# A change to a kernel

A Trainium2 kernel in Tile for eight cores. Each change is traced through the code before it is run; then its result is given, and at the end why.

## The inputs

From the reference program:

~~~python
D_MODEL = 1024
BATCH = 1
SEQ = 1024
DEPTH = 1
D_CONV_A = D_MODEL
D_CONV_B = D_MODEL
K_SHORT = 3
K_CONF = 31
D_IN = 3 * D_CONV_A + 2 * D_CONV_B + 2 * D_MODEL
N_GROUPS = 4
EXPERTS_PER_GROUP = 8
N_EXPERTS = N_GROUPS * EXPERTS_PER_GROUP
TOP_K = 2
D_EXPERT = D_MODEL // 2
BLOCK_ROWS = 128
RMS_EPS = 1e-6
LN_EPS = 1e-5
kernel_name = "hybrid_shortconv_conformer_hmoe_block"
_drawn_inputs = setup_float32
def setup_float32(seed: int = 0) -> dict:
    key = jax.random.key(0)
    ks = jax.random.split(key, 24)
    D, L = D_MODEL, DEPTH
    def nrm(k, shape, scale):
        return jax.random.normal(k, shape, jnp.float32) * scale
    return {
        "x": nrm(ks[0], (BATCH, SEQ, D), 1.0),
        "c": nrm(ks[1], (BATCH, D), 1.0),
        "w_ada": nrm(ks[2], (L, D, 6 * D), 0.5 * D ** -0.5),
        "b_ada": nrm(ks[3], (L, 6 * D), 0.02),
        "g_norm1": 1.0 + nrm(ks[4], (L, D), 0.05),
        "w_in": nrm(ks[5], (L, D, D_IN), D ** -0.5),
        "conv_a": nrm(ks[6], (L, K_SHORT, D_CONV_A), K_SHORT ** -0.5),
        "w_a_out": nrm(ks[7], (L, D_CONV_A, D), D_CONV_A ** -0.5),
        "conv_b": nrm(ks[8], (L, K_CONF, D_CONV_B), K_CONF ** -0.5),
        "b_conv_b": nrm(ks[9], (L, D_CONV_B), 0.02),
        "ln_conv_g": 1.0 + nrm(ks[10], (L, D_CONV_B), 0.05),
        "ln_conv_b": nrm(ks[11], (L, D_CONV_B), 0.02),
        "w_b_out": nrm(ks[12], (L, D_CONV_B, D), D_CONV_B ** -0.5),
        "w_o": nrm(ks[13], (L, D, D), D ** -0.5),
        "g_norm2": 1.0 + nrm(ks[14], (L, D), 0.05),
        "w_router_g": nrm(ks[15], (L, D, N_GROUPS), D ** -0.5),
        "b_router_g": nrm(ks[16], (L, N_GROUPS), 0.01),
        "w_router_e": nrm(ks[17], (L, D, N_EXPERTS), D ** -0.5),
        "b_router_e": nrm(ks[18], (L, N_EXPERTS), 0.01),
        "w_gate": nrm(ks[19], (L, N_EXPERTS, D, D_EXPERT), D ** -0.5),
        "w_up": nrm(ks[20], (L, N_EXPERTS, D, D_EXPERT), D ** -0.5),
        "w_down": nrm(ks[21], (L, N_EXPERTS, D_EXPERT, D), D_EXPERT ** -0.5),
        "g_final": 1.0 + nrm(ks[22], (D,), 0.05),
    }
def setup_float32(seed=0):
    import zlib
    import numpy as np
    out = dict(_drawn_inputs(seed))
    spreads = {}
    factors = {'b_conv_b': 8.0,
     'ln_conv_g': 6.513,
     'ln_conv_b': 8.0,
     'g_norm2': 3.245,
     'b_router_g': 8.0,
     'b_router_e': 6.962}
    for name, (base, spread) in spreads.items():
        noise = np.random.default_rng([zlib.crc32(name.encode()), seed]).standard_normal(out[name].shape)
        drawn = base * np.exp(spread * noise) if base else spread * noise
        out[name] = __import__('jax').numpy.asarray(drawn.astype(out[name].dtype))
    for name, factor in factors.items():
        out[name] = (out[name] * factor).astype(out[name].dtype)
    return out
def setup_inputs():
    return {k: jnp.asarray(v).astype(jnp.bfloat16) for k, v in setup_float32(0).items()}
~~~

## The kernel

This version passes the check below. Parts that the changes do not touch are left out, as marked.

~~~python
from concourse import mybir
import concourse.bass as bass
from concourse import masks
from concourse.replica_groups import get_cc_xor_peer_info
BF = mybir.dt.bfloat16
F32 = mybir.dt.float32
F16 = mybir.dt.float16
U32 = mybir.dt.uint32
I32 = mybir.dt.int32
ALU = mybir.AluOpType
ACTF = mybir.ActivationFunctionType
RG = [list(range(8))]
ALL = ("core_a", "core_b", "hbm")
class Pinned:
    def __init__(self, tc, engine):
        self.tc, self.engine = tc, engine
    def __getattr__(self, name):
        call = getattr(self.engine, name)
        def pinned(*a, **k):
            ins = call(*a, **k)
            return ins if ins is None else self.tc.keep_in_program_order(ins)
        return pinned
def input_shard_spec():
    return {
        "conv_a": (None, None, ALL),
        "conv_b": (None, None, ALL),
        "b_conv_b": (None, ALL),
        "w_gate": (None, ALL, None, None),
        "w_up": (None, ALL, None, None),
        "w_down": (None, ALL, None, None),
    }
def kernel(tc, ins, outs):
    nc = tc.nc
    with nc.allow_non_contiguous_dma(reason="small vectors"):
        _body(tc, nc, ins, outs)
def _body(tc, nc, ins, outs):
    from contextlib import ExitStack
    es = ExitStack()
    with es:
        cst = es.enter_context(tc.tile_pool(name="cst", bufs=1))
        wp = es.enter_context(tc.tile_pool(name="wp", bufs=6))
        wk = es.enter_context(tc.tile_pool(name="wk", bufs=1))
        ps = es.enter_context(tc.tile_pool(name="ps", bufs=1, space=bass.MemoryType.PSUM))
        dr = es.enter_context(tc.tile_pool(name="dr", bufs=1, space=bass.MemoryType.DRAM))
        def big(name, dt=BF):
            return wp.tile([128, 8192], dt, name=name, tag="s16")
        def t2(name, shape, dt):
            return wk.tile(shape, dt, name=name, tag="t2", bufs=9)
        def t4(name, shape, dt=F32):
            return wk.tile(shape, dt, name=name, tag="t4", bufs=4)
        def t8(name, shape, dt):
            return wk.tile(shape, dt, name=name, tag="t8", bufs=3)
        def bank(dtype=F32):
            n = 512 if dtype == F32 else 1024
            return ps.tile([128, n], dtype, name="bank", tag="bank", bufs=8)
        V, A, T, G = (Pinned(tc, e) for e in (nc.vector, nc.scalar, nc.tensor, nc.gpsimd))
        queue = []
        def dep(a, b):
            tc.add_manual_dep(a.ins, b.ins.name, mybir.DependencyInfo(mybir.DependencyClass.Sync, mybir.DependencyReason.DATA),
                              reason="pace")
        def bulk(out, in_, window=4, after=None):
            d = nc.sync.dma_start(out=out, in_=in_)
            if after is not None:
                dep(d, after)
            if len(queue) >= window:
                dep(d, queue[-window])
            queue.append(d)
            return d
        ug = wk.tile([128, 1056], F16, name="ug")
        nc.vector.memset(ug[:], 0.0)
        def warm(n):
            p = bank()
            for _ in range(n):
                T.matmul(p[:], idb[:], ug[:, 0:512], start=True, stop=True)
        pid = nc.sync.partition_id()
        vecA = cst.tile([16, 128], BF, name="vecA")
# ... lines 77 to 80 left out
        for q in range(2):
            bulk(wada1[:, 4 * q:4 * q + 4, :], w_ada[:, 4 * q:4 * q + 4, bass.ds(pid * 256, 256)])
        bada1 = cst.tile([2, 256], BF, name="bada1")
        nc.vector.memset(bada1[:], 0.0)
        nc.sync.dma_start(out=bada1[0:1, :], in_=ins["b_ada"][:, bass.ds(pid * 256, 256)])
        xr_t = big("xr")
        xr = xr_t[:].rearrange("p (n d) -> p n d", n=8)
        x_v = ins["x"][0].rearrange("(n p) d -> p n d", p=128)
        for n in range(8):
            bulk(xr[:, n, :], x_v[:, n, :])
        B_, C_, X_, U_, V_, GA_, GB_ = range(7)
        win_t = big("win")
        win = win_t[:, 0:7168].rearrange("p (s k c) -> p s k c", k=8, s=7)
        w_in = ins["w_in"][0].rearrange("(k p) (s c) -> p s k c", p=128, s=7)
        cb = cst.tile([8, 512], BF, name="cb")
        nc.vector.memset(cb[:], 0.0)
        cva = cst.tile([20, 128], BF, name="cva")
        def load_win(s):
            bulk(win[:, s, :, :], w_in[:, s, :, bass.ds(pid * 128, 128)])
# ... lines 100 to 111 left out
        bada2 = cst.tile([1, 512], BF, name="bada2")
# ... lines 113 to 117 left out
        id32 = cst.tile([128, 128], F32, name="id32")
        idb = cst.tile([128, 128], BF, name="idb")
# ... lines 120 to 122 left out
        idh = cst.tile([8, 8], F16, name="idh")
        nc.vector.tensor_copy(idh[:], id32[0:8, 0:8])
        onesb = cst.tile([128, 128], BF, name="onesb")
        nc.vector.memset(onesb[:], 1.0)
        mhalf = cst.tile([128, 8], F32, name="mhalf")
        nc.vector.memset(mhalf[:], -0.5)
        ones1 = cst.tile([1, 2], BF, name="ones1")
        nc.vector.memset(ones1[:], 0.0)
        nc.vector.memset(ones1[:, 0:1], 1.0)
        dum = cst.tile([128, 2], F32, name="dum")
# ... lines 133 to 135 left out
        vTa = cst.tile([128, 16], F32, name="vTa")
        V.tensor_copy(vTa[:], pv[:, 0:16])
        g1T = vTa[:, 8:16]
        scf = cst.tile([128, 8], F32, name="scf")
        A.activation(scf[:], vTa[:, 0:8], ACTF.Silu)
        scb = cst.tile([128, 8, 2], F16, name="scb")
# ... lines 142 to 148 left out
        ss = cst.tile([128, 8], F32, name="ss")
        rst = cst.tile([128, 8], F32, name="rst")
        dgx = wk.tile([128, 8, 128], F16, name="dgx", tag="dgx")
        hT_t = big("hT", F16)
        hT = hT_t[:].rearrange("p (k t) -> p k t", k=8)
        def square(n, eng):
            junk = t2("junk", [128, 1024], BF)
            if eng is A:
                A.activation(junk[:], xr[:, n, :], ACTF.Square, accum_out=ss[:, n:n + 1])
            else:
                V.scalar_tensor_tensor(junk[:], xr[:, n, :], 1.0, xr[:, n, :], ALU.mult, ALU.mult, accum_out=ss[:, n:n + 1])
        def rst_of(a, b):
            V.tensor_scalar(rst[:, a:b], ss[:, a:b], 1.0 / 1024, 1e-6, ALU.mult, ALU.add)
            G.tensor_tensor(rst[:, a:b], rst[:, a:b], mhalf[:, a:b], ALU.pow)
        def dg_of(m, eng):
            if eng is A:
                A.activation(dgx[:, m, :], id32[:], ACTF.Copy, scale=rst[:, m:m + 1])
            else:
                V.tensor_scalar(dgx[:, m, :], id32[:], rst[:, m:m + 1], None, ALU.mult)
        square(0, A)
        mod1 = cst.tile([2, 256], F32, name="mod1")
        V.tensor_copy(mod1[:], pm[0:2, 0:256])
        modr = cst.tile([16, 256], F32, name="modr")
# ... lines 172 to 184 left out
        square(5, V)
        def xhat(hf, ns, ks, banks):
            for n in ns:
                for k, p in zip(ks, banks):
                    T.matmul(p[:, n * 128:(n + 1) * 128], xr[:, 4 * hf + n, k * 128:(k + 1) * 128], dgx[:, 4 * hf + n, :], start=True, stop=True)
        def modulate(hf, ks, banks):
            for k, p in zip(ks, banks):
                o = hT[:, k, hf * 512:(hf + 1) * 512]
                if k % 2 == 0:
                    V.tensor_scalar(o, p[:], A1[:, k:k + 1], modT[:, k:k + 1], ALU.mult, ALU.add)
                else:
                    A.activation(o, p[:], ACTF.Identity, bias=modT[:, k:k + 1], scale=A1[:, k:k + 1])
        first = [bank() for _ in range(6)]
# ... lines 198 to 201 left out
        mrow = cst.tile([128, 2, 8, 2], F32, name="mrow")
        V.tensor_copy(mrow[:].rearrange("p j r h -> p (j r h)"), pmT[:, 0:32])
        modT_ = cst.tile([128, 8, 2], F32, name="modT")
        V.tensor_tensor(modT_[:].rearrange("p r j -> p j r"), mrow[:, :, :, 0], mrow[:, :, :, 1], ALU.add)
        modT = modT_[:].rearrange("p r j -> p (r j)")
        A1 = cst.tile([128, 8], F32, name="A1")
# ... lines 208 to 216 left out
        xo = cst.tile([128, 1024], BF, name="xo")
        wa_t, wb_t, wo_t = big("wa"), big("wb"), big("wo")
        wa = wa_t[:].rearrange("p (k f) -> p k f", k=8)
        wb = wb_t[:].rearrange("p (k f) -> p k f", k=8)
        wo = wo_t[:].rearrange("p (k f) -> p k f", k=8)
        for t, nm in ((wa, "w_a_out"), (wb, "w_b_out"), (wo, "w_o")):
            v = ins[nm][0].rearrange("(k p) f -> p k f", p=128)
            for q in range(4):
                bulk(t[:, 2 * q:2 * q + 2, :], v[:, 2 * q:2 * q + 2, :])
        bulk(xo[:], ins["x"][0][bass.ds(pid * 128, 128), :])
        g2b = cst.tile([128, 1024], BF, name="g2b")
        bulk(g2b[:], ins["g_norm2"][:].to_broadcast([128, 1024]))
        wr = cst.tile([128, 8, 36], BF, name="wr")
        bulk(wr[:, :, 0:4], ins["w_router_g"][0].rearrange("(k p) f -> p k f", p=128))
        bulk(wr[:, :, 4:36], ins["w_router_e"][0].rearrange("(k p) f -> p k f", p=128))
        rb = cst.tile([128, 36], BF, name="rb")
        bulk(rb[:, 0:4], ins["b_router_g"][:].to_broadcast([128, 4]))
        bulk(rb[:, 4:36], ins["b_router_e"][:].to_broadcast([128, 32]))
        triu = cst.tile([128, 128], BF, name="triu")
        nc.gpsimd.affine_select(out=triu[:], in_=onesb[:], pattern=[[1, 128]], base=0, channel_multiplier=-1,
                                compare_op=ALU.is_gt, fill=0.0)
        iof = cst.tile([128, 128], F32, name="iof")
        nc.gpsimd.iota(iof[:], pattern=[[1, 128]], base=0, channel_multiplier=0, allow_small_or_imprecise_dtypes=True)
        thr = cst.tile([128, 8], F32, name="thr")
        nc.gpsimd.iota(thr[:], pattern=[[128, 8]], base=128, channel_multiplier=0, allow_small_or_imprecise_dtypes=True)
        iob = cst.tile([128, 128], BF, name="iob")
        nc.gpsimd.tensor_copy(iob[:], iof[:])
        tok = cst.tile([128, 8, 4], F32, name="tok")
        nc.gpsimd.iota(tok[:], pattern=[[128, 8], [0, 4]], base=0, channel_multiplier=1, allow_small_or_imprecise_dtypes=True)
        dump = cst.tile([128, 1], F32, name="dump")
        nc.gpsimd.iota(dump[:], pattern=[[1, 1]], base=1024, channel_multiplier=1, allow_small_or_imprecise_dtypes=True)
        wrf = cst.tile([128, 8, 36], F32, name="wrf")
        nc.gpsimd.tensor_copy(wrf[:], wr[:])
        vals = cst.tile([128, 8, 4, 3], F16, name="vals")
# ... lines 251 to 257 left out
        cvT = cst.tile([128, 52], F32, name="cvT")
        nc.vector.tensor_copy(cvT[:], pc[:, 0:52])
        lng, lnb = cvT[:, 36:44], cvT[:, 44:52]
        mask = cst.tile([128, 32], F32, name="mask")
# ... lines 262 to 265 left out
        Wd = cst.tile([128, 32, 32], BF, name="Wd")
        nc.vector.tensor_tensor(Wd[:], mask[:].unsqueeze(1).to_broadcast([128, 32, 32]),
                                cvT[:, 0:32].unsqueeze(2).to_broadcast([128, 32, 32]), ALU.mult)
        diag = cst.tile([128, 3, 128], BF, name="diag")
        for j in range(3):
            nc.vector.tensor_scalar(diag[:, j, :], idb[:], cvT[:, 32 + j:33 + j], None, ALU.mult)
        def zhalf(s, h, eng=nc.tensor):
            p = bank()
            for k in range(8):
                eng.matmul(p[:], win[:, s, k, :], hT[:, k, h * 512:(h + 1) * 512], start=(k == 0), stop=(k == 7))
            return p
# ... lines 277 to 279 left out
        pa = wk.tile([128, 1026], F16, name="pa")
        nc.vector.memset(pa[:], 0.0)
        snd1 = t4("snd1", [128, 8, 2, 128], F16)
        rcv1 = cst.tile([128, 8, 2, 128], F16, name="rcv1")
        def second_half():
            for q in range(2):
                ks = range(4 * q, 4 * q + 4)
                banks = [bank() for _ in ks]
                xhat(1, range(4), ks, banks)
                modulate(1, ks, banks)
# ... lines 290 to 312 left out
        mod2 = cst.tile([1, 512], F16, name="mod2")
        nc.vector.tensor_tensor(mod2[:], pm2[0:1, :], bada2[:], ALU.add)
        modr2 = cst.tile([8, 512], F16, name="modr2")
# ... lines 316 to 331 left out
        def a2a(dst, src):
            d = dst[:].rearrange("p r a t -> p r (a t)")
            s = src[:].rearrange("p r a t -> p r (a t)")
            with tc.collective(replica_groups=RG, shared_outs=[dst[:]], sems=1) as cc:
                inc = cc.remote_dma_broadcast_einops(d, s, remote_sem=cc.sems[0], rearrange="R p S f -> S p R f")
                cc.wait_inc(cc.sems[0], inc, acquire=[dst[:]])
# ... lines 338 to 340 left out
        def gate(i, h):
            z = zhalf((GA_, GB_)[i], h, T)
            A.activation(snd2[:, 4 * h:4 * h + 4, i, :], z[:].rearrange("p (s t) -> p s t", s=4), ACTF.Tanh, scale=0.5)
# ... lines 344 to 350 left out
        sh2T = cst.tile([128, 32], F16, name="sh2T")
# ... lines 352 to 357 left out
        cr = cst.tile([128, 36], F32, name="cr")
# ... lines 359 to 364 left out
        st = cst.tile([128, 4], F32, name="st")
# ... lines 366 to 370 left out
        ones32 = cst.tile([128, 128], F32, name="ones32")
# ... lines 372 to 376 left out
        part = dr.tile([1152, 1024], BF, name="part")
        zer = wk.tile([128, 1024], BF, name="zer", tag="dgx")
        nc.vector.memset(zer[:], 0.0)
        gu = [None] * 4
        dn = [None] * 4
        def load_gu(e, half, after=None):
            if half == 0:
                t = big("gu")
                gu[e] = [t[:, 4096 * i:4096 * (i + 1)].rearrange("p (k f) -> p k f", k=8) for i in range(2)]
            v = ins[("w_gate", "w_up")[half]][0, e].rearrange("(k p) f -> p k f", p=128)
            for q in range(4):
                bulk(gu[e][half][:, 2 * q:2 * q + 2, :], v[:, 2 * q:2 * q + 2, :], after=after if q == 0 else None)
        def load_dn(e, after=None):
            if e % 2 == 0:
                t = big("dn")
                dn[e:e + 2] = [t[:, 4096 * i:4096 * (i + 1)].rearrange("p (k f) -> p k f", k=4) for i in range(2)]
            v = ins["w_down"][0, e].rearrange("(k p) f -> p k f", p=128)
            for r in range(4):
                bulk(dn[e][:, r:r + 1, :], v[:, r:r + 1, :], after=after if r == 0 else None)
        load_gu(0, 0)
        load_gu(0, 1, usq_done)
# ... lines 398 to 404 left out
        ohs = cst.tile([8, 8, 128], F16, name="ohs")
        nc.vector.tensor_copy(ohs[:], id32[0:8, 0:8].unsqueeze(2).to_broadcast([8, 8, 128]))
        bm = t8("bm", [128, 3, 1024], F16)
        gt1, sh2, gt2 = bm[:, 0, :], bm[:, 1, :], bm[:, 2, :]
        A2 = cst.tile([128, 1024], F32, name="A2")
        def row(j):
            p = bank()
            T.matmul(p[:], ohs[:, j, :], modr2[:], start=True, stop=True)
            return p
        def row_copy(dst, j, scale=1.0):
            for h in range(2):
                A.activation(dst[:, h * 512:(h + 1) * 512], row(j + h)[:], ACTF.Copy, scale=scale)
# ... lines 417 to 450 left out
        x1 = cst.tile([128, 1024], F32, name="x1")
# ... lines 452 to 455 left out
        ss2 = cst.tile([128, 4], F32, name="ss2")
# ... lines 457 to 472 left out
        def rstd(dst, a, b):
            V.tensor_tensor(dst, a, b, ALU.add)
            V.tensor_scalar(dst, dst, 1.0 / 1024, 1e-6, ALU.mult, ALU.add)
            G.tensor_tensor(dst, dst, mhalf[:, 0:1], ALU.pow)
# ... lines 477 to 481 left out
        h2all = dr.tile([1024, 1024], BF, name="h2all")
        lg = cst.tile([128, 40], F32, name="lg")
        V.memset(lg[:], -1e30)
        V.scalar_tensor_tensor(lg[:, 0:4], pl[:, 0:4], ss2[:, 2:3], cr[:, 0:4], ALU.mult, ALU.add)
        le = cst.tile([128, 32], F32, name="le")
        V.scalar_tensor_tensor(le[:], pl[:, 4:36], ss2[:, 2:3], cr[:, 4:36], ALU.mult, ALU.add)
        gm = cst.tile([128, 8], F32, name="gm")
        gi = cst.tile([128, 8], U32, name="gi")
        V.max_with_indices(gm[:], gi[:], lg[:, 0:8])
        r_ = cst.tile([128, 16], F32, name="r_")
        V.tensor_copy(r_[:, 0:1], gi[:, 0:1])
        V.tensor_scalar(r_[:, 1:2], gm[:, 0:1], -1.0, None, ALU.mult)
        ex = cst.tile([128, 4], F32, name="ex")
        A.activation(ex[:], lg[:, 0:4], ACTF.Exp, bias=r_[:, 1:2], accum_out=r_[:, 2:3])
        pen = cst.tile([128, 4], F32, name="pen")
# ... lines 497 to 499 left out
        em = cst.tile([128, 8], F32, name="em")
        ei = cst.tile([128, 8], U32, name="ei")
# ... lines 502 to 509 left out
        w32 = cst.tile([128, 2, 32], F32, name="w32")
        V.tensor_scalar(w32[:, 0, :], iof[:, 0:32], r_[:, 4:5], r_[:, 9:10], ALU.is_equal, ALU.mult)
        V.tensor_scalar(w32[:, 1, :], iof[:, 0:32], r_[:, 5:6], r_[:, 10:11], ALU.is_equal, ALU.mult)
        ws = cst.tile([128, 8, 4], F32, name="ws")
        V.tensor_tensor(ws[:].rearrange("p s e -> p (s e)"), w32[:, 0, :], w32[:, 1, :], ALU.add)
        wl = cst.tile([128, 8, 4], F32, name="wl")
        with tc.collective(replica_groups=RG, shared_outs=[h2all[:], wl[:]], sems=2) as cc:
            inc0 = cc.remote_dma_broadcast_einops(h2all[:], h2b[:], remote_sem=cc.sems[0], repeat="R p f -> S (R p) f")
            inc1 = cc.remote_dma_broadcast_einops(wl[:], ws[:], remote_sem=cc.sems[1], rearrange="R p S e -> S p R e")
            cc.wait_inc(cc.sems[1], inc1, acquire=[wl[:]])
            cc.wait_inc(cc.sems[0], inc0, acquire=[h2all[:]])
        row_copy(gt2, 6)
        sel = cst.tile([128, 8, 4], BF, name="sel")
        got_wl = nc.vector.tensor_scalar(sel[:], wl[:], 0.0, None, ALU.is_gt)
        load_dn(0, got_wl)
        nsel = cst.tile([128, 32], F32, name="nsel")
        nc.vector.tensor_scalar(nsel[:], wl[:].rearrange("p r e -> p (r e)"), 0.0, 4096.0, ALU.is_le, ALU.mult)
        def ranks(flags, n, p):
            nc.tensor.matmul(p[:, 0:8 * n], triu[:], flags[:].rearrange("p r e -> p (r e)"), start=True, stop=False)
            for j in range(7):
                nc.tensor.matmul(p[:, n * (j + 1):8 * n], onesb[:], flags[:, j:j + 1, :].to_broadcast([128, 7 - j, n]), start=False, stop=(j == 6))
            return p
        prk = ranks(sel, 4, bank())
        pcnt = bank()
        for R in range(8):
            nc.tensor.matmul(pcnt[:, 0:4], onesb[:], sel[:, R, :], start=(R == 0), stop=(R == 7))
        rk = cst.tile([128, 8, 4], F32, name="rk")
        nc.vector.tensor_tensor(rk[:].rearrange("p r e -> p (r e)"), prk[:, 0:32], nsel[:], ALU.add)
        rkb = cst.tile([128, 8, 4], BF, name="rkb")
        nc.vector.tensor_copy(rkb[:], rk[:])
        nc.vector.scalar_tensor_tensor(vals[:, :, :, 1], tok[:], -1024.0, rk[:], ALU.add, ALU.subtract)
        nc.vector.tensor_copy(vals[:, :, :, 2], wl[:])
        over = cst.tile([128, 5], F32, name="over")
        V.tensor_scalar(over[:, 0:4], pcnt[:, 0:4], -128.0, 0.0, ALU.add, ALU.max)
        V.tensor_reduce(over[:, 4:5], over[:, 0:4], mybir.AxisListType.X, ALU.add)
        overi = cst.tile([128, 7], I32, name="overi")
        V.memset(overi[:, 5:6], 0)
        V.tensor_copy(overi[:, 0:5], over[:])
        V.tensor_scalar(overi[:, 6:7], over[:, 4:5], 0.0, None, ALU.is_equal)
        gix = cst.tile([128, 4], U32, name="gix")
        six = cst.tile([128, 4], U32, name="six")
        wsl = cst.tile([128, 4], F32, name="wsl")
        xe_t = t8("xe", [128, 4, 1024], BF)
        xes = [xe_t[:, e, :] for e in range(4)]
        def slots(rank, val, ix, xe, n, own=None):
            S, pix = own or (t2("S", [128, 8, 128], BF)[:], bank())
            V.tensor_tensor(S, iob[:].unsqueeze(1).to_broadcast([128, 8, 128]), rank.to_broadcast([128, 8, 128]), ALU.is_equal)
            for R in range(8):
                T.matmul(pix[:, 0:2 + n], S[:, R, :], val(R), start=(R == 0), stop=(R == 7))
            gi_, si_, w_ = ix
            A.copy(gi_, pix[:, 0:1])
            got = nc.gpsimd.indirect_dma_start(out=xe, out_offset=None, in_=h2all[:], in_offset=bass.IndirectOffsetOnAxis(ap=gi_, axis=0))
            A.activation(si_, pix[:, 1:2], ACTF.Identity, bias=dump[:, 0:1])
            A.copy(w_, pix[:, 2:2 + n])
            return got
        engines = [mybir.EngineType.PE, mybir.EngineType.DVE, mybir.EngineType.Activation, mybir.EngineType.Pool, mybir.EngineType.SP]
        for e in range(4):
            if e == 1:
                fits = nc.values_load(overi[0:1, 6:7], engines=engines, min_val=0, max_val=1)
            got = slots(rkb[:, :, e:e + 1], lambda R: vals[:, R, e, :], [t[:, e:e + 1] for t in (gix, six, wsl)], xes[e], 1)
            if e < 3:
                warm(2)
        load_gu(2, 1, got)
        load_dn(1)
        for h in range(2):
# ... lines 575 to 577 left out
        gfb = cst.tile([128, 1024], BF, name="gfb")
        bulk(gfb[:], ins["g_final"].rearrange("(o f) -> o f", o=1).to_broadcast([128, 1024]))
        XT = [t2("xeT", [128, 8, 128], BF) for _ in range(2)]
        SG = [t2("sg", [128, 512], F32) for _ in range(2)]
        HH = [t2("hh", [128, 4, 128], BF) for _ in range(2)]
        YY = [t2("Y", [128, 1024], BF) for _ in range(2)]
        PGU = [[bank(), bank()] for _ in range(2)]
        PY = [bank() for _ in range(3)]
        PF = bank(BF)
        def front(xe, xeT):
            for k in range(8):
                nc.tensor.transpose(PF[:, k * 128:(k + 1) * 128], xe[:, k * 128:(k + 1) * 128], idb[:])
            nc.scalar.copy(xeT, PF[:].rearrange("p (k t) -> p k t", k=8))
        def mid(e, xeT, banks, sg, hh):
            for p, w in zip(banks, gu[e]):
                for j in range(4):
                    c = slice(j * 128, (j + 1) * 128)
                    for k in range(8):
                        nc.tensor.matmul(p[:, c], w[:, k, c], xeT[:, k, :], start=(k == 0), stop=(k == 7))
            nc.scalar.activation(sg, banks[0][:], ACTF.Silu)
            nc.vector.tensor_tensor(hh, banks[1][:].rearrange("p (j t) -> p j t", j=4), sg.rearrange("p (j t) -> p j t", j=4), ALU.mult)
        def down(e, hhT, scale):
            for h in range(2):
                py = PY[turn[0] % 3]
                turn[0] += 1
                for k in range(4):
                    nc.tensor.matmul(py[:], hhT[:, k, :], dn[e][:, k, h * 512:(h + 1) * 512], start=(k == 0), stop=(k == 3))
                scale(py, slice(h * 512, (h + 1) * 512))
        turn = [0]
        def add_rows(Y, ix):
            nc.gpsimd.indirect_dma_start(out=part[:], out_offset=bass.IndirectOffsetOnAxis(ap=ix, axis=0),
                                         in_=Y, in_offset=None, compute_op=ALU.add)
        def first(e):
            front(xes[e], XT[e % 2][:])
        def main(e):
            mid(e, XT[e % 2][:], PGU[e % 2], SG[e % 2][:], HH[e % 2][:])
        def back(e):
            Y = YY[e % 2]
            down(e, HH[e % 2], lambda py, c: nc.vector.scalar_tensor_tensor(Y[:, c], py[:], wsl[:, e:e + 1], gt2[:, c], ALU.mult, ALU.mult))
            add_rows(Y[:], six[:, e:e + 1])
        osel = cst.tile([128, 8, 4], F32, name="osel")
        oany = cst.tile([128, 8, 1], BF, name="oany")
        ork = cst.tile([128, 8, 1], F32, name="ork")
        orkb = cst.tile([128, 8, 1], BF, name="orkb")
        oval = cst.tile([128, 8, 6], F16, name="oval")
        oix, osix = cst.tile([128, 1], U32, name="oix"), cst.tile([128, 1], U32, name="osix")
        ow = cst.tile([128, 4], F32, name="ow")
        ocnt = cst.tile([128, 10], F32, name="ocnt")
        o8 = t8("o8", [128, 4, 1024], BF)
        oxe, oY = o8[:, 0, :], o8[:, 1, :]
        oS, oxeT = (o8[:, i, :].rearrange("p (k t) -> p k t", k=8) for i in (2, 3))
        o4 = t4("o4", [128, 1024])
        osg = o4[:, 0:512]
        ohh = t2("ohh", [128, 4, 128], BF)
        oacc = t4("oacc", [128, 1024])
        def over_slots():
            nc.vector.tensor_copy(orkb[:], ork[:])
            nc.vector.scalar_tensor_tensor(oval[:, :, 1:2], tok[:, :, 0:1], -1024.0, ork[:], ALU.add, ALU.subtract)
            slots(orkb[:], lambda R: oval[:, R, :], [oix[:], osix[:], ow[:]], oxe, 4, (oS, PY[1]))
        def over_expert(e, between=lambda: None):
            mid(e, oxeT, PGU[(e + 1) % 2], osg, ohh[:])
            between()
            down(e, ohh, lambda py, c: nc.vector.scalar_tensor_tensor(oacc[:, c], py[:], ow[:, e:e + 1], oacc[:, c], ALU.mult, ALU.add))
        def over_rows():
            nc.vector.tensor_tensor(oY, oacc[:], gt2[:], ALU.mult)
            add_rows(oY, osix[:])
        def has_over(e):
            return nc.values_load(overi[0:1, e:e + 1], engines=engines[:4], min_val=0, max_val=1024) > 0
        for t in [HH[1], ohh, o8]:
            nc.vector.memset(t[:, 0, 0:1], 0.0)
        for t in [SG[1], *YY, o4, oacc]:
            nc.vector.memset(t[:, 0:1], 0.0)
        for t in [*PGU[1], *PY]:
            nc.tensor.matmul(t[:], idb[:], ug[:, 0:512], start=True, stop=True)
        first(0)
        first(1)
        main(0)
        with tc.If(fits) as cmp:
            for e in range(1, 4):
                if e < 3:
                    first(e + 1)
                main(e)
                back(e - 1)
            back(3)
        with cmp.Else():
            nc.vector.tensor_scalar(osel[:], rk[:], 2048.0, None, ALU.is_lt)
            nc.vector.scalar_tensor_tensor(osel[:], rk[:], 128.0, osel[:], ALU.is_ge, ALU.mult)
            nc.vector.tensor_reduce(oany[:], osel[:], mybir.AxisListType.X, ALU.max)
            nc.vector.tensor_copy(oval[:, :, 0:1], tok[:, :, 0:1])
            nc.vector.tensor_tensor(oval[:, :, 2:6], osel[:], wl[:], ALU.mult)
            nc.vector.memset(oacc[:], 0.0)
            ranks(oany, 1, PY[0])
            for R in range(8):
                nc.tensor.matmul(PY[0][:, 8:9], onesb[:], oany[:, R, :], start=(R == 0), stop=(R == 7))
            nc.vector.tensor_scalar(ork[:], oany[:], -8192.0, 8192.0, ALU.mult, ALU.add)
            nc.vector.tensor_tensor(ork[:, :, 0], ork[:, :, 0], PY[0][:, 0:8], ALU.add)
            nc.vector.tensor_scalar(ocnt[:, 0:8], thr[:], PY[0][:, 8:9], None, ALU.is_lt)
            nc.vector.tensor_reduce(ocnt[:, 8:9], ocnt[:, 0:8], mybir.AxisListType.X, ALU.add)
            nc.vector.tensor_copy(overi[:, 5:6], ocnt[:, 8:9])
            over_slots()
            main(1)
            front(oxe, oxeT)
            for e in range(4):
                if e == 2:
                    main(2)
                step = (lambda: back(0), lambda: first(2), lambda: back(1), lambda: first(3))[e]
                with tc.If(has_over(e)) as cmp1:
                    over_expert(e, step)
                with cmp1.Else():
                    step()
            over_rows()
            main(3)
            back(2)
            back(3)
            more = nc.values_load(overi[0:1, 5:6], engines=engines, min_val=0, max_val=8)
            with tc.If(more > 0):
                with tc.For_i(0, more, 1):
                    nc.vector.tensor_scalar(ork[:], ork[:], -128.0, None, ALU.add)
                    over_slots()
                    front(oxe, oxeT)
                    nc.vector.memset(oacc[:], 0.0)
                    for e in range(4):
                        with tc.If(has_over(e)):
                            over_expert(e)
                    over_rows()
        warm(30)
        mrc_t = big("mrc")
        mrc = mrc_t[:].rearrange("p (q r f) -> p q r f", q=4, r=8)
        pieces = [mrc[:, q] for q in range(4)]
        with tc.collective(replica_groups=RG, shared_outs=pieces, sems=4) as cc:
            for q in range(4):
                inc = cc.remote_dma_broadcast_einops(pieces[q], part[0:1024, q * 256:(q + 1) * 256], remote_sem=cc.sems[q],
# ... lines 710 to 714 left out
        ss3 = cst.tile([128, 8], F32, name="ss3")
# ... lines 716 to 726 left out
        G.tensor_tensor(ss3[:, 5:6], ss3[:, 4:5], mhalf[:, 0:1], ALU.pow)
        ob = t2("ob", [128, 4, 256], BF)
        oall_t = big("oall")
        oall = oall_t[:].rearrange("p (q r d) -> p q r d", q=4, r=8)
        o_v = outs[0][0].rearrange("(r p) (q d) -> p q r d", p=128, q=4)
        for q in range(4):
            c = slice(q * 256, (q + 1) * 256)
            if q % 2 == 0:
                V.tensor_scalar(ob[:, q, :], xg[:, c], ss3[:, 5:6], None, ALU.mult)
# ... lines 736 to 754 left out
~~~

## The check

Each version is built for the chip and then run in the instruction-level simulator with its race detector on. The run must end, and the outputs must be finite and agree with the reference within bounds. A version can fail by a data race, a semaphore race, a deadlock, NaN or inf, wrong values, a read of memory that it has not written, or a refusal by the build. The simulator fills memory that was never written with NaN and refuses most reads of bytes that still belong to an earlier tile. Tile gives a tile its slot at its first write; tiles of one tag take their slots in the order in which the code first writes them, while other ready work may be reordered; a deadlock over slots is found when the kernel is built.

## Change 1, to the kernel above

~~~diff
--- before.py
+++ after.py
@@ -38,12 +38,14 @@
     es = ExitStack()
     with es:
         cst = es.enter_context(tc.tile_pool(name="cst", bufs=1))
-        wp = es.enter_context(tc.tile_pool(name="wp", bufs=6))
+        wp = es.enter_context(tc.tile_pool(name="wp", bufs=1))
         wk = es.enter_context(tc.tile_pool(name="wk", bufs=1))
         ps = es.enter_context(tc.tile_pool(name="ps", bufs=1, space=bass.MemoryType.PSUM))
         dr = es.enter_context(tc.tile_pool(name="dr", bufs=1, space=bass.MemoryType.DRAM))
-        def big(name, dt=BF):
-            return wp.tile([128, 8192], dt, name=name, tag="s16")
+        arena = wp.tile([128, 6, 8192], BF, name="arena")
+        def big(slot, dt=BF):
+            a = arena[:, slot, :]
+            return a if dt == BF else a.bitcast(dt)
         def t2(name, shape, dt):
             return wk.tile(shape, dt, name=name, tag="t2", bufs=9)
         def t4(name, shape, dt=F32):
@@ -83,13 +85,13 @@
         bada1 = cst.tile([2, 256], BF, name="bada1")
         nc.vector.memset(bada1[:], 0.0)
         nc.sync.dma_start(out=bada1[0:1, :], in_=ins["b_ada"][:, bass.ds(pid * 256, 256)])
-        xr_t = big("xr")
-        xr = xr_t[:].rearrange("p (n d) -> p n d", n=8)
+        xr_t = big(0)
+        xr = xr_t.rearrange("p (n d) -> p n d", n=8)
         x_v = ins["x"][0].rearrange("(n p) d -> p n d", p=128)
         for n in range(8):
             bulk(xr[:, n, :], x_v[:, n, :])
         B_, C_, X_, U_, V_, GA_, GB_ = range(7)
-        win_t = big("win")
+        win_t = big(1)
         win = win_t[:, 0:7168].rearrange("p (s k c) -> p s k c", k=8, s=7)
         w_in = ins["w_in"][0].rearrange("(k p) (s c) -> p s k c", p=128, s=7)
         cb = cst.tile([8, 512], BF, name="cb")
@@ -149,8 +151,8 @@
         ss = cst.tile([128, 8], F32, name="ss")
         rst = cst.tile([128, 8], F32, name="rst")
         dgx = wk.tile([128, 8, 128], F16, name="dgx", tag="dgx")
-        hT_t = big("hT", F16)
-        hT = hT_t[:].rearrange("p (k t) -> p k t", k=8)
+        hT_t = big(2, F16)
+        hT = hT_t.rearrange("p (k t) -> p k t", k=8)
         def square(n, eng):
             junk = t2("junk", [128, 1024], BF)
             if eng is A:
@@ -215,10 +217,10 @@
         for m in range(4, 8):
             dg_of(m, (A, V)[m % 2])
         xo = cst.tile([128, 1024], BF, name="xo")
-        wa_t, wb_t, wo_t = big("wa"), big("wb"), big("wo")
-        wa = wa_t[:].rearrange("p (k f) -> p k f", k=8)
-        wb = wb_t[:].rearrange("p (k f) -> p k f", k=8)
-        wo = wo_t[:].rearrange("p (k f) -> p k f", k=8)
+        wa_t, wb_t, wo_t = big(3), big(4), big(5)
+        wa = wa_t.rearrange("p (k f) -> p k f", k=8)
+        wb = wb_t.rearrange("p (k f) -> p k f", k=8)
+        wo = wo_t.rearrange("p (k f) -> p k f", k=8)
         for t, nm in ((wa, "w_a_out"), (wb, "w_b_out"), (wo, "w_o")):
             v = ins[nm][0].rearrange("(k p) f -> p k f", p=128)
             for q in range(4):
@@ -238,7 +240,7 @@
         iof = cst.tile([128, 128], F32, name="iof")
         nc.gpsimd.iota(iof[:], pattern=[[1, 128]], base=0, channel_multiplier=0, allow_small_or_imprecise_dtypes=True)
         thr = cst.tile([128, 8], F32, name="thr")
-        nc.gpsimd.iota(thr[:], pattern=[[128, 8]], base=128, channel_multiplier=0, allow_small_or_imprecise_dtypes=True)
+        nc.gpsimd.iota(thr[:], pattern=[[128, 8]], base=0, channel_multiplier=0, allow_small_or_imprecise_dtypes=True)
         iob = cst.tile([128, 128], BF, name="iob")
         nc.gpsimd.tensor_copy(iob[:], iof[:])
         tok = cst.tile([128, 8, 4], F32, name="tok")
@@ -381,14 +383,14 @@
         dn = [None] * 4
         def load_gu(e, half, after=None):
             if half == 0:
-                t = big("gu")
+                t = big(e)
                 gu[e] = [t[:, 4096 * i:4096 * (i + 1)].rearrange("p (k f) -> p k f", k=8) for i in range(2)]
             v = ins[("w_gate", "w_up")[half]][0, e].rearrange("(k p) f -> p k f", p=128)
             for q in range(4):
                 bulk(gu[e][half][:, 2 * q:2 * q + 2, :], v[:, 2 * q:2 * q + 2, :], after=after if q == 0 else None)
         def load_dn(e, after=None):
             if e % 2 == 0:
-                t = big("dn")
+                t = big(4 + e // 2)
                 dn[e:e + 2] = [t[:, 4096 * i:4096 * (i + 1)].rearrange("p (k f) -> p k f", k=4) for i in range(2)]
             v = ins["w_down"][0, e].rearrange("(k p) f -> p k f", p=128)
             for r in range(4):
@@ -524,12 +526,13 @@
         load_dn(0, got_wl)
         nsel = cst.tile([128, 32], F32, name="nsel")
         nc.vector.tensor_scalar(nsel[:], wl[:].rearrange("p r e -> p (r e)"), 0.0, 4096.0, ALU.is_le, ALU.mult)
-        def ranks(flags, n, p):
+        def ranks(flags, n):
+            p = bank()
             nc.tensor.matmul(p[:, 0:8 * n], triu[:], flags[:].rearrange("p r e -> p (r e)"), start=True, stop=False)
             for j in range(7):
                 nc.tensor.matmul(p[:, n * (j + 1):8 * n], onesb[:], flags[:, j:j + 1, :].to_broadcast([128, 7 - j, n]), start=False, stop=(j == 6))
             return p
-        prk = ranks(sel, 4, bank())
+        prk = ranks(sel, 4)
         pcnt = bank()
         for R in range(8):
             nc.tensor.matmul(pcnt[:, 0:4], onesb[:], sel[:, R, :], start=(R == 0), stop=(R == 7))
@@ -539,34 +542,35 @@
         nc.vector.tensor_copy(rkb[:], rk[:])
         nc.vector.scalar_tensor_tensor(vals[:, :, :, 1], tok[:], -1024.0, rk[:], ALU.add, ALU.subtract)
         nc.vector.tensor_copy(vals[:, :, :, 2], wl[:])
-        over = cst.tile([128, 5], F32, name="over")
-        V.tensor_scalar(over[:, 0:4], pcnt[:, 0:4], -128.0, 0.0, ALU.add, ALU.max)
-        V.tensor_reduce(over[:, 4:5], over[:, 0:4], mybir.AxisListType.X, ALU.add)
-        overi = cst.tile([128, 7], I32, name="overi")
-        V.memset(overi[:, 5:6], 0)
-        V.tensor_copy(overi[:, 0:5], over[:])
-        V.tensor_scalar(overi[:, 6:7], over[:, 4:5], 0.0, None, ALU.is_equal)
+        over = cst.tile([128, 8], F32, name="over")
+        nc.vector.memset(over[:], -1e9)
+        V.tensor_scalar(over[:, 0:4], pcnt[:, 0:4], -128.0, None, ALU.add)
+        ocnt = cst.tile([128, 33], F32, name="ocnt")
+        V.tensor_tensor(ocnt[:, 0:32].rearrange("p (e i) -> p e i", e=4), over[:, 0:4].unsqueeze(2).to_broadcast([128, 4, 8]),
+                        thr[:].unsqueeze(1).to_broadcast([128, 4, 8]), ALU.is_gt)
+        V.tensor_reduce(ocnt[:, 32:33], ocnt[:, 0:32], mybir.AxisListType.X, ALU.add)
+        overi = cst.tile([128, 2], I32, name="overi")
+        V.tensor_copy(overi[:, 0:1], ocnt[:, 32:33])
         gix = cst.tile([128, 4], U32, name="gix")
         six = cst.tile([128, 4], U32, name="six")
         wsl = cst.tile([128, 4], F32, name="wsl")
         xe_t = t8("xe", [128, 4, 1024], BF)
         xes = [xe_t[:, e, :] for e in range(4)]
-        def slots(rank, val, ix, xe, n, own=None):
-            S, pix = own or (t2("S", [128, 8, 128], BF)[:], bank())
-            V.tensor_tensor(S, iob[:].unsqueeze(1).to_broadcast([128, 8, 128]), rank.to_broadcast([128, 8, 128]), ALU.is_equal)
+        def slots(rank, val, ix, xe, between=lambda: None):
+            S, pix = t2("S", [128, 8, 128], BF), bank()
+            V.tensor_tensor(S[:], iob[:].unsqueeze(1).to_broadcast([128, 8, 128]), rank.to_broadcast([128, 8, 128]), ALU.is_equal)
+            between()
             for R in range(8):
-                T.matmul(pix[:, 0:2 + n], S[:, R, :], val(R), start=(R == 0), stop=(R == 7))
+                T.matmul(pix[:, 0:3], S[:, R, :], val(R), start=(R == 0), stop=(R == 7))
             gi_, si_, w_ = ix
             A.copy(gi_, pix[:, 0:1])
             got = nc.gpsimd.indirect_dma_start(out=xe, out_offset=None, in_=h2all[:], in_offset=bass.IndirectOffsetOnAxis(ap=gi_, axis=0))
             A.activation(si_, pix[:, 1:2], ACTF.Identity, bias=dump[:, 0:1])
-            A.copy(w_, pix[:, 2:2 + n])
+            A.copy(w_, pix[:, 2:3])
             return got
         engines = [mybir.EngineType.PE, mybir.EngineType.DVE, mybir.EngineType.Activation, mybir.EngineType.Pool, mybir.EngineType.SP]
         for e in range(4):
-            if e == 1:
-                fits = nc.values_load(overi[0:1, 6:7], engines=engines, min_val=0, max_val=1)
-            got = slots(rkb[:, :, e:e + 1], lambda R: vals[:, R, e, :], [t[:, e:e + 1] for t in (gix, six, wsl)], xes[e], 1)
+            got = slots(rkb[:, :, e:e + 1], lambda R: vals[:, R, e, :], [t[:, e:e + 1] for t in (gix, six, wsl)], xes[e])
             if e < 3:
                 warm(2)
         load_gu(2, 1, got)
@@ -578,131 +582,99 @@
         gfb = cst.tile([128, 1024], BF, name="gfb")
         bulk(gfb[:], ins["g_final"].rearrange("(o f) -> o f", o=1).to_broadcast([128, 1024]))
         XT = [t2("xeT", [128, 8, 128], BF) for _ in range(2)]
-        SG = [t2("sg", [128, 512], F32) for _ in range(2)]
-        HH = [t2("hh", [128, 4, 128], BF) for _ in range(2)]
-        YY = [t2("Y", [128, 1024], BF) for _ in range(2)]
-        PGU = [[bank(), bank()] for _ in range(2)]
-        PY = [bank() for _ in range(3)]
-        PF = bank(BF)
         def front(xe, xeT):
+            p = bank(BF)
             for k in range(8):
-                nc.tensor.transpose(PF[:, k * 128:(k + 1) * 128], xe[:, k * 128:(k + 1) * 128], idb[:])
-            nc.scalar.copy(xeT, PF[:].rearrange("p (k t) -> p k t", k=8))
-        def mid(e, xeT, banks, sg, hh):
-            for p, w in zip(banks, gu[e]):
+                T.transpose(p[:, k * 128:(k + 1) * 128], xe[:, k * 128:(k + 1) * 128], idb[:])
+            A.copy(xeT[:], p[:].rearrange("p (k t) -> p k t", k=8))
+        def mid(w, xeT):
+            pg, pu = bank(), bank()
+            for half, p in enumerate((pg, pu)):
                 for j in range(4):
-                    c = slice(j * 128, (j + 1) * 128)
                     for k in range(8):
-                        nc.tensor.matmul(p[:, c], w[:, k, c], xeT[:, k, :], start=(k == 0), stop=(k == 7))
-            nc.scalar.activation(sg, banks[0][:], ACTF.Silu)
-            nc.vector.tensor_tensor(hh, banks[1][:].rearrange("p (j t) -> p j t", j=4), sg.rearrange("p (j t) -> p j t", j=4), ALU.mult)
-        def down(e, hhT, scale):
+                        T.matmul(p[:, j * 128:(j + 1) * 128], w(half, k, j), xeT[:, k, :], start=(k == 0), stop=(k == 7))
+            sg = t2("sg", [128, 512], F32)
+            A.activation(sg[:], pg[:], ACTF.Silu)
+            hh = t2("hh", [128, 4, 128], BF)
+            V.tensor_tensor(hh[:], pu[:].rearrange("p (j t) -> p j t", j=4), sg[:].rearrange("p (j t) -> p j t", j=4), ALU.mult)
+            return hh
+        def back(w, hh, weight, ix):
+            Y = t2("Y", [128, 1024], BF)
             for h in range(2):
-                py = PY[turn[0] % 3]
-                turn[0] += 1
+                c = slice(h * 512, (h + 1) * 512)
+                py = bank()
                 for k in range(4):
-                    nc.tensor.matmul(py[:], hhT[:, k, :], dn[e][:, k, h * 512:(h + 1) * 512], start=(k == 0), stop=(k == 3))
-                scale(py, slice(h * 512, (h + 1) * 512))
-        turn = [0]
-        def add_rows(Y, ix):
+                    T.matmul(py[:], hh[:, k, :], w(k, c), start=(k == 0), stop=(k == 3))
+                V.scalar_tensor_tensor(Y[:, c], py[:], weight, gt2[:, c], ALU.mult, ALU.mult)
             nc.gpsimd.indirect_dma_start(out=part[:], out_offset=bass.IndirectOffsetOnAxis(ap=ix, axis=0),
-                                         in_=Y, in_offset=None, compute_op=ALU.add)
-        def first(e):
-            front(xes[e], XT[e % 2][:])
+                                         in_=Y[:], in_offset=None, compute_op=ALU.add)
+        rk2 = cst.tile([128, 8, 4], F32, name="rk2")
+        om = cst.tile([128, 8], F32, name="om")
+        oi = cst.tile([128, 8], U32, name="oi")
+        oh = cst.tile([128, 5], F32, name="oh")
+        orw = cst.tile([128, 2, 8, 4], F32, name="orw")
+        ors = cst.tile([128, 2, 8, 1], F32, name="ors")
+        orb = cst.tile([128, 8, 1], BF, name="orb")
+        oval = cst.tile([128, 8, 3], F16, name="oval")
+        oix, osix = cst.tile([128, 1], U32, name="oix"), cst.tile([128, 1], U32, name="osix")
+        ow = cst.tile([128, 1], F32, name="ow")
+        oxe = t2("oxe", [128, 1024], BF)
+        oxT = t2("oxT", [128, 8, 128], BF)
+        def over_slots(between=lambda: None):
+            V.max_with_indices(om[:], oi[:], over[:])
+            V.tensor_copy(oh[:, 4:5], oi[:, 0:1])
+            V.tensor_copy(overi[:, 1:2], oi[:, 0:1])
+            V.tensor_scalar(oh[:, 0:4], iof[:, 0:4], oh[:, 4:5], None, ALU.is_equal)
+            V.tensor_tensor(orw[:, 0], rk2[:], oh[:, 0:4].unsqueeze(1).to_broadcast([128, 8, 4]), ALU.mult)
+            V.tensor_tensor(orw[:, 1], wl[:], oh[:, 0:4].unsqueeze(1).to_broadcast([128, 8, 4]), ALU.mult)
+            V.tensor_reduce(ors[:], orw[:], mybir.AxisListType.X, ALU.add)
+            V.tensor_copy(orb[:], ors[:, 0])
+            V.scalar_tensor_tensor(oval[:, :, 1:2], tok[:, :, 0:1], -1024.0, ors[:, 0], ALU.add, ALU.subtract)
+            V.tensor_copy(oval[:, :, 2:3], ors[:, 1])
+            slots(orb[:], lambda R: oval[:, R, :], [oix[:], osix[:], ow[:]], oxe[:], between)
+            V.scalar_tensor_tensor(over[:, 0:4], oh[:, 0:4], -128.0, over[:, 0:4], ALU.mult, ALU.add)
+            V.scalar_tensor_tensor(rk2[:], oh[:, 0:4].unsqueeze(1).to_broadcast([128, 8, 4]), -128.0, rk2[:], ALU.mult, ALU.add)
+        def over_e():
+            return nc.values_load(overi[0:1, 1:2], engines=engines[:1], min_val=0, max_val=3)
+        def over_mid():
+            e = over_e()
+            return mid(lambda half, k, j: arena[:, bass.ds(e, 1), half * 4096 + k * 512 + j * 128:half * 4096 + k * 512 + j * 128 + 128].rearrange("p s f -> p (s f)"), oxT)
+        dnv = arena[:, 4:6, :].rearrange("p s (h k f) -> p (s h) k f", h=2, k=4)
+        def over_back(hh):
+            e = over_e()
+            back(lambda k, c: dnv[:, bass.ds(e, 1), k, c].rearrange("p s f -> p (s f)"), hh, ow[:], osix[:])
         def main(e):
-            mid(e, XT[e % 2][:], PGU[e % 2], SG[e % 2][:], HH[e % 2][:])
-        def back(e):
-            Y = YY[e % 2]
-            down(e, HH[e % 2], lambda py, c: nc.vector.scalar_tensor_tensor(Y[:, c], py[:], wsl[:, e:e + 1], gt2[:, c], ALU.mult, ALU.mult))
-            add_rows(Y[:], six[:, e:e + 1])
-        osel = cst.tile([128, 8, 4], F32, name="osel")
-        oany = cst.tile([128, 8, 1], BF, name="oany")
-        ork = cst.tile([128, 8, 1], F32, name="ork")
-        orkb = cst.tile([128, 8, 1], BF, name="orkb")
-        oval = cst.tile([128, 8, 6], F16, name="oval")
-        oix, osix = cst.tile([128, 1], U32, name="oix"), cst.tile([128, 1], U32, name="osix")
-        ow = cst.tile([128, 4], F32, name="ow")
-        ocnt = cst.tile([128, 10], F32, name="ocnt")
-        o8 = t8("o8", [128, 4, 1024], BF)
-        oxe, oY = o8[:, 0, :], o8[:, 1, :]
-        oS, oxeT = (o8[:, i, :].rearrange("p (k t) -> p k t", k=8) for i in (2, 3))
-        o4 = t4("o4", [128, 1024])
-        osg = o4[:, 0:512]
-        ohh = t2("ohh", [128, 4, 128], BF)
-        oacc = t4("oacc", [128, 1024])
-        def over_slots():
-            nc.vector.tensor_copy(orkb[:], ork[:])
-            nc.vector.scalar_tensor_tensor(oval[:, :, 1:2], tok[:, :, 0:1], -1024.0, ork[:], ALU.add, ALU.subtract)
-            slots(orkb[:], lambda R: oval[:, R, :], [oix[:], osix[:], ow[:]], oxe, 4, (oS, PY[1]))
-        def over_expert(e, between=lambda: None):
-            mid(e, oxeT, PGU[(e + 1) % 2], osg, ohh[:])
-            between()
-            down(e, ohh, lambda py, c: nc.vector.scalar_tensor_tensor(oacc[:, c], py[:], ow[:, e:e + 1], oacc[:, c], ALU.mult, ALU.add))
-        def over_rows():
-            nc.vector.tensor_tensor(oY, oacc[:], gt2[:], ALU.mult)
-            add_rows(oY, osix[:])
-        def has_over(e):
-            return nc.values_load(overi[0:1, e:e + 1], engines=engines[:4], min_val=0, max_val=1024) > 0
-        for t in [HH[1], ohh, o8]:
-            nc.vector.memset(t[:, 0, 0:1], 0.0)
-        for t in [SG[1], *YY, o4, oacc]:
-            nc.vector.memset(t[:, 0:1], 0.0)
-        for t in [*PGU[1], *PY]:
-            nc.tensor.matmul(t[:], idb[:], ug[:, 0:512], start=True, stop=True)
-        first(0)
-        first(1)
-        main(0)
-        with tc.If(fits) as cmp:
-            for e in range(1, 4):
-                if e < 3:
-                    first(e + 1)
-                main(e)
-                back(e - 1)
-            back(3)
-        with cmp.Else():
-            nc.vector.tensor_scalar(osel[:], rk[:], 2048.0, None, ALU.is_lt)
-            nc.vector.scalar_tensor_tensor(osel[:], rk[:], 128.0, osel[:], ALU.is_ge, ALU.mult)
-            nc.vector.tensor_reduce(oany[:], osel[:], mybir.AxisListType.X, ALU.max)
-            nc.vector.tensor_copy(oval[:, :, 0:1], tok[:, :, 0:1])
-            nc.vector.tensor_tensor(oval[:, :, 2:6], osel[:], wl[:], ALU.mult)
-            nc.vector.memset(oacc[:], 0.0)
-            ranks(oany, 1, PY[0])
-            for R in range(8):
-                nc.tensor.matmul(PY[0][:, 8:9], onesb[:], oany[:, R, :], start=(R == 0), stop=(R == 7))
-            nc.vector.tensor_scalar(ork[:], oany[:], -8192.0, 8192.0, ALU.mult, ALU.add)
-            nc.vector.tensor_tensor(ork[:, :, 0], ork[:, :, 0], PY[0][:, 0:8], ALU.add)
-            nc.vector.tensor_scalar(ocnt[:, 0:8], thr[:], PY[0][:, 8:9], None, ALU.is_lt)
-            nc.vector.tensor_reduce(ocnt[:, 8:9], ocnt[:, 0:8], mybir.AxisListType.X, ALU.add)
-            nc.vector.tensor_copy(overi[:, 5:6], ocnt[:, 8:9])
-            over_slots()
-            main(1)
-            front(oxe, oxeT)
-            for e in range(4):
-                if e == 2:
-                    main(2)
-                step = (lambda: back(0), lambda: first(2), lambda: back(1), lambda: first(3))[e]
-                with tc.If(has_over(e)) as cmp1:
-                    over_expert(e, step)
-                with cmp1.Else():
-                    step()
-            over_rows()
-            main(3)
-            back(2)
-            back(3)
-            more = nc.values_load(overi[0:1, 5:6], engines=engines, min_val=0, max_val=8)
-            with tc.If(more > 0):
-                with tc.For_i(0, more, 1):
-                    nc.vector.tensor_scalar(ork[:], ork[:], -128.0, None, ALU.add)
-                    over_slots()
-                    front(oxe, oxeT)
-                    nc.vector.memset(oacc[:], 0.0)
-                    for e in range(4):
-                        with tc.If(has_over(e)):
-                            over_expert(e)
-                    over_rows()
+            return mid(lambda half, k, j: gu[e][half][:, k, j * 128:(j + 1) * 128], XT[e % 2])
+        def finish(e, hh):
+            back(lambda k, c: dn[e][:, k, c], hh, wsl[:, e:e + 1], six[:, e:e + 1])
+        V.tensor_scalar(rk2[:], rk[:], -128.0, None, ALU.add)
+        V.tensor_copy(oval[:, :, 0:1], tok[:, :, 0:1])
+        more = nc.values_load(overi[0:1, 0:1], engines=engines, min_val=0, max_val=32)
+        def fronts():
+            front(xes[0], XT[0])
+            front(xes[1], XT[1])
+        over_slots(fronts)
+        hh = {0: main(0)}
+        for e in range(1, 4):
+            if e < 3:
+                front(xes[e + 1], XT[(e + 1) % 2])
+            hh[e] = main(e)
+            if e == 3:
+                with tc.If(more > 0):
+                    front(oxe, oxT)
+                    over_hh = over_mid()
+            finish(e - 1, hh[e - 1])
+        with tc.If(more > 0):
+            over_back(over_hh)
+        finish(3, hh[3])
+        with tc.If(more > 1):
+            with tc.For_i(1, more, 1):
+                over_slots()
+                front(oxe, oxT)
+                over_back(over_mid())
         warm(30)
-        mrc_t = big("mrc")
-        mrc = mrc_t[:].rearrange("p (q r f) -> p q r f", q=4, r=8)
+        mrc_t = big(0)
+        mrc = mrc_t.rearrange("p (q r f) -> p q r f", q=4, r=8)
         pieces = [mrc[:, q] for q in range(4)]
         with tc.collective(replica_groups=RG, shared_outs=pieces, sems=4) as cc:
             for q in range(4):
@@ -726,8 +698,8 @@
         V.tensor_scalar(ss3[:, 4:5], ss3[:, 4:5], 1.0 / 1024, 1e-6, ALU.mult, ALU.add)
         G.tensor_tensor(ss3[:, 5:6], ss3[:, 4:5], mhalf[:, 0:1], ALU.pow)
         ob = t2("ob", [128, 4, 256], BF)
-        oall_t = big("oall")
-        oall = oall_t[:].rearrange("p (q r d) -> p q r d", q=4, r=8)
+        oall_t = big(1)
+        oall = oall_t.rearrange("p (q r d) -> p q r d", q=4, r=8)
         o_v = outs[0][0].rearrange("(r p) (q d) -> p q r d", p=128, q=4)
         for q in range(4):
             c = slice(q * 256, (q + 1) * 256)
~~~

### Trace

1. Diff order.
 - `wp` becomes one tile `arena` [128, 6, 8192] BF, and `big(slot)` is a view of it. Slots: xr 0, win 1, hT 2 (bitcast F16), wa/wb/wo 3/4/5.
 - `thr` base 128 becomes 0.
 - `load_gu` uses slot e, `load_dn` slot 4 + e // 2.
 - `ranks` takes its own bank.
 - `over` is 8 wide, `ocnt` 33, `overi` 2. `fits` goes.
 - `slots` takes its own S and bank, plus a `between`.
 - The expert code allocates banks and t2 tiles per call. The If/Else becomes one overflow block per pass, its expert chosen at run time.
 - mrc uses slot 0, oall slot 1.

2. Arena size. Six old slots of 8192 × 2 bytes are 98304 bytes per partition; `arena` is 6 × 16384 = 98304. New constants (`orw` 256, `rk2` 128, `ocnt` 132 and small ones) replace `osel`, `oval` and others; growth is a few hundred bytes. The sum cannot be formed from the printed lines. F16 and BF are both 2 bytes, so `a.bitcast(dt)` keeps the 8192 columns.

3. Does a reused slot still hold a live tenant? gu[0] replaces xr, gu[1] win, gu[2] hT, gu[3] wa, dn[0:2] wb, dn[2:4] wo. Each load is traced after its old tenant's readers, except that lines 398 to 404 and 575 to 577 are left out. Overlapping accesses to one tile get an ordering edge, so a load waits for the old reads instead of for a release. Old contents are now plain bytes of the same tile, so no foreign-tile read arises. mrc enters slot 0 as a collective output, with `shared_outs=pieces` naming the views; they follow main(0) and the run-time reads in trace order.

4. Can an SP load wait on something behind it? `load_gu(0, 0)` needs xr free, `load_dn(0, got_wl)` needs wb free and wl received, `load_gu(2, 1, got)` needs the last gather. None of those producers needs a later weight load: gathers need h2all and the router only. `values_load` of `more` on SP needs `overi`, which V writes before the gathers. No cycle appears in the printed lines.

5. Count of extra passes. `over[:, 0:4]` is count − 128; thr is now 0, 128, ..., 896. For a count of 128, over = 0 and 0 > 0 fails: 0 passes. For 129: one. For 300: over = 172, above 0 and 128: two passes. For 1024: over = 896, above seven entries: seven passes, 128 + 896 rows. `ocnt[:, 32:33]` sums all 32, matching `max_val=32`. All columns read are written first, and columns 4:8 of `over` hold −1e9.

6. Which expert is chosen? `V.max_with_indices(om[:], oi[:], over[:])` has eight inputs, as `lg[:, 0:8]` had. The true columns are at least −128, above −1e9, so index 0..3. `oh[:, 0:4]` compares `iof[:, 0:4]` with it: one-hot. After each pass `over` and `rk2` lose 128 for that expert only. Counts 300 and 140: over 172, 12; pick 0 → 44; pick 0 → −84; pick 1 → −116. Three passes, and the count was 2 + 1 = 3.

7. Are ranks right? `rk2 = rk − 128`. A selected row of rank 130 gives 2, matches slot 2, and its value is tok − 1024 − 2; with dump 1026 it returns tok. The magnitude is at most 1151, exact in F16. A row of rank 50 gives −78, no match. An unselected row is 4096 or more and, after eight subtractions, at least 3072. Rounding to bf16 cannot bring any value of 128 or more below 128. After pass two the served rows are negative.

8. The unconditional first `over_slots` when `more` is 0: no rank matches, S is zero, so gather index 0, scatter index 1024 + p, weight 0. Values up to about −6000 are finite in F16, and zero times them is zero. The gather reads row 0 of h2all into `oxe`; nothing further uses it. `oval` column 0 is written by the line above `more`, columns 1 and 2 in `over_slots`, so all three are written before the matmuls.

9. Run-time weight views. `arena[:, bass.ds(e, 1), half * 4096 + k * 512 + j * 128:...]` equals `gu[e][half][:, k, j * 128:...]`, whose k step is 512. For e = 3, half 1, k 7, j 3 the end is 4096 + 3584 + 512 = 8192, in bounds. `dnv` merges s (step 8192) with h (step 4096): one step of 4096, count 4; entry 3 is slot 5, second half, which is dn[3]. Only PE uses e, and `engines[:1]` is PE. The partition dim stays dim 0.

10. Is e stable between the two If blocks? `overi[:, 1:2]` is written in `over_slots` alone; the next write is in the For_i, after `over_back`. Do all weights exist? Both blocks follow main(3) in trace order, and dn[3] is loaded by `load_dn`; its call is in the lines left out, but `finish(3, ...)` needs it too. The run-time slice spans those writes, so the read waits.

11. A tile first written in one If and read in another: `oxT` and `over_hh` are written under `more > 0` and read under `more > 0` or `more > 1`, which implies it. No path reads them unwritten. Could the discrete If starve for slots? At e == 3 it needs three banks; earlier banks belong to main(3) and finish(1), both traced before it, and their readers need nothing inside. t2 live at that point: XT pair at most, oxe, oxT, hh[2], hh[3], then sg and hh: eight of nine; Y and sg of earlier experts drain alone. finish(2) comes after and needs only Y and two banks.

12. Loop body: pix, p, pg, pu, py, py are six banks of eight; S, sg, hh, Y with oxe and oxT are six of nine t2. The banks, S, sg, hh and Y end inside the iteration.

13. Scatter-add. In each DMA the selected rows are distinct and empty slots use distinct rows 1024 + p, so indices are unique. The Trainium skill's DMA page warns that accumulates on the same bytes must be separated by a wait on the earlier one; `part` is a Tile tile, so successive accesses receive that wait.

14. PSUM operands: `V.tensor_tensor(hh, pu, sg)` and `V.scalar_tensor_tensor(Y, py, weight, gt2)` each take one PSUM tensor, within the limit the Trainium skill gives on PSUM. GpSimd reads only SBUF. In `mid` each column range j closes its eight-k group before the next `start=True`, so a cleared bit never meets an open group. `pix` has one group.

15. Weighing: no certain failure appears. The riskiest access is the run-time matmul read of `arena` across slots 0 to 5 before mrc reuses slot 0. It closes by trace order on one tile and by the exact index arithmetic of step 9. Residual doubt lies in tiles first written inside an If and in run-time operand addresses. The forecast is a pass.

Verdict before the run: it passes the check (chance of passing: 71 in 100).

### Result

The version passed the check.

## Why change 1 passed

A near version read memory that it had not written, or went out of bounds:

~~~text
concourse.bass_interp.WorkerFailure: Worker process crashed during simulation: 1 (exit code 1), 2 (exit code 1), 3 (exit code 1), 4 (exit code 1), 5 (exit code 1), 6 (exit code 1), 7 (exit code 1)
Worker 1 raised ValueError: Out of bounds access - some indices were bigger than the bounds check: 1023. The first is 523776 as a uint32, in I-1282.
(The other workers' errors are in this exception's `raised`, and on stderr.)
~~~

From that version to this one:

~~~diff
--- before.py
+++ after.py
@@ -544,5 +544,5 @@
         nc.vector.tensor_copy(vals[:, :, :, 2], wl[:])
         over = cst.tile([128, 8], F32, name="over")
-        nc.vector.memset(over[:], -1.0)
+        nc.vector.memset(over[:], -1e9)
         V.tensor_scalar(over[:, 0:4], pcnt[:, 0:4], -128.0, None, ALU.add)
         ocnt = cst.tile([128, 33], F32, name="ocnt")
~~~

Deciding rule, from the code: the first `over_slots(fronts)` runs even when `more` is 0, so its pick must still be a real expert. `V.max_with_indices(om[:], oi[:], over[:])` ranges over eight columns, four of them padding.

`nc.vector.memset(over[:], -1e9)` keeps the padding below every count − 128, which is at least −128, so the index is 0 to 3. An expert of at most 128 rows then has `rk2` from −128 to −1 on its rows and at least 3968 elsewhere. `S` is zero, and the gather index is 0.

The near version pads with −1.0. Where every count is at most 126, the largest column is padding, likely index 4. `oh[:, 0:4]` is then all zero, `ors` is zero for all 1024 tokens, and every token matches slot 0. The matmul sums `tok`: 0 + ... + 1023 = 523776, exactly the message's index, above the bound of 1023. I-1282 is thus likely the gather from `h2all` in `slots`.

The workers listed are 1 to 7; the one not listed may have had an expert of 127 rows or more, but the message does not say.

The trace in hindsight. Step 6 decided it: "at least −128, above −1e9, so index 0..3"; step 8 carries it through the pass with `more` 0 to gather index 0. Step 15 ranks the run-time `arena` read above this padding, which the near run shows to be the tighter place.

One loose bound, which leaves the conclusion standing: step 8's "up to about −6000". A token's rank is at most its own number, so an unselected row's value is tok − rank − 4992, of magnitude at most 4992; still finite in F16.

Steps 3, 4 and 10 rested partly on left-out lines. The pass shows that the build accepts tiles first written inside an If and run-time operand addresses. It does not show that those blocks ran. A pick of padding needs every count at most 126, so `more` was 0 on worker 1 and likely on 2 to 7, and nothing printed shows that the worker not listed had an overflow. Steps 9 to 12 therefore rest on the code for what happens inside the blocks; the chip is not run.

To carry over. When a change picks an index by a maximum over a padded row and runs that pick unconditionally, check that the padding lies below every real value, also where no real entry qualifies, and follow the resulting index into the gather.
